# A change to a kernel

A Trainium2 kernel in raw Bass. Each change is traced through the code before it is run; then its result is given, and at the end why.

## The inputs

From the reference program:

~~~python
D_MODEL = 1024
BATCH = 1
SEQ = 256
DEPTH = 4
N_MIXERS = 3
CHUNK = 64
LN_EPS = 1e-5
RMS_EPS = 1e-6
L2_EPS = 1e-6
DN_ALPHA = (2 * DEPTH) ** 0.25
DN_BETA = (8 * DEPTH) ** -0.25
D_FF = ((8 * D_MODEL + 3 * 256 - 1) // (3 * 256)) * 256
GDN_DK = 128
GDN_DV = 128
GDN_HEADS = D_MODEL // GDN_DK
GDN_KEY = GDN_HEADS * GDN_DK
GDN_VAL = GDN_HEADS * GDN_DV
GDN_CONV = 4
GDN_QKV = 2 * GDN_KEY + GDN_VAL
GDN_IN = GDN_QKV + GDN_VAL + 2 * GDN_HEADS
HGRN_DK = 128
HGRN_HEADS = D_MODEL // HGRN_DK
HGRN_DV = D_MODEL // HGRN_HEADS
HGRN_IN = 4 * D_MODEL
GLA_HEADS = 4
GLA_KEY = D_MODEL // 2
GLA_DK = GLA_KEY // GLA_HEADS
GLA_VAL = D_MODEL
GLA_DV = GLA_VAL // GLA_HEADS
GLA_RANK = 16
GLA_TAU = 16.0
GLA_IN = 2 * GLA_KEY + 2 * GLA_VAL + GLA_RANK
N_GDN = (DEPTH + 2) // 3
N_HGRN = (DEPTH + 1) // 3
N_GLA = DEPTH // 3
F32 = jnp.float32
DEPTH_2 = 2
GROUP_WIDTH = D_MODEL // 4
HEAD_DIM = 64
N_HEADS_GROUP = GROUP_WIDTH // HEAD_DIM
D_MIX = 4 * GROUP_WIDTH
MOBA_TOPK = 3
def setup_inputs(seed=0):
    out = dict(first_inputs(seed))
    for name, value in second_inputs(seed + 1).items():
        if name != "x":
            out[name + "_2"] = value
    return out
def setup_inputs(seed=0):
    import zlib
    import numpy as np
    out = dict(_drawn_inputs(seed))
    spreads = {}
    factors = {'gdn_norm_w': 7.412,
     'hgrn_lb_logits': 8.0,
     'hgrn_norm_w': 8.0,
     'gla_b_gk': 6.282,
     'gla_norm_w': 8.0,
     'ssm_conv_b_2': 4.29,
     'ffn_conv_b_2': 3.595}
    for name, (base, spread) in spreads.items():
        noise = np.random.default_rng([zlib.crc32(name.encode()), seed]).standard_normal(out[name].shape)
        drawn = base * np.exp(spread * noise) if base else spread * noise
        out[name] = __import__('jax').numpy.asarray(drawn.astype(out[name].dtype))
    for name, factor in factors.items():
        out[name] = (out[name] * factor).astype(out[name].dtype)
    return out
~~~

## The kernel

This version passes the check below. Parts that the changes do not touch are left out, as marked.

~~~python
from contextlib import ExitStack
import numpy as np
import concourse.bass as bass
from concourse import mybir
F32 = mybir.dt.float32
F32R = mybir.dt.float32r
I32 = mybir.dt.int32
U32 = mybir.dt.uint32
ACT = mybir.ActivationFunctionType
ALU = mybir.AluOpType
AX = mybir.AxisListType
P = 128
T = 256
D = 1024
KT = D // P
DEPTH = 4
DN_ALPHA = (2 * DEPTH) ** 0.25
F_TILES = 2816 // P
F_STEPS = F_TILES // 2
F_PAIRS = (F_STEPS - 5) // 2
RING = 6
HI = 3
EXTRA = HI
SLOT = 2048
HALF = 128
ALL = slice(0, T)
HALF2 = HALF // 2
TRI = 3 * HALF
TWO_PI = [6.28125, 0.0019350051879882812]
TWO_PI.append(float(2 * np.pi - sum(TWO_PI)))
# ... lines 31 to 36 stand in the diff
        self.strides = {}
        self.written = None
    def restart(self):
        self.loop = None
        self.written = self.written is not None
class Signal:
    def __init__(self, book, sem, name):
        self.book, self.sem, self.name, self.n = book, sem, name, 0
        self.base = None
    def _value(self):
        loop = self.book.loop
        if loop is None:
            return self.n
        if self.base is None or self.base[0] is not loop:
            self.base = (loop, self.n)
            loop.signals.append((self, self.n))
        stride = self.book.strides.get((loop.name, self.name), 0)
        return self.n + loop.i * stride if stride else self.n
    def tick(self, *key):
        self._value()
        self.n += 1
        loop = self.book.loop
        if key:
            self.book.marks[(self.name,) + key] = (self.n, loop and loop.name)
        return self.sem, 1
    def name_also(self, *key):
        self.book.marks[(self.name,) + key] = (self.n, None)
    def at(self, *key, ago=0):
        n, name = self.book.marks[(self.name,) + key] if self.book.written else \
            self.book.marks.get((self.name,) + key, (1, None))
        if name is not None:
            stride = self.book.strides.get((name, self.name), 0)
            loop = self.book.loop
            if loop is not None and loop.name == name:
                return self.sem, (n - ago * stride) + loop.i * stride
            n += stride * (self.book.strides.get((name, "count"), 1) - 1)
        return self.sem, n
    def now(self):
        return self.sem, self._value()
class Loop:
    def __init__(self, book, eng, name, count):
        self.book, self.eng, self.name, self.count = book, eng, name, count
    def __enter__(self):
        self.signals = []
        self.fori = self.eng.Fori(0, self.count)
        self.i = self.fori.__enter__()
        self.book.loop = self
# ... lines 84 to 92 left out
class Psum:
# ... lines 94 to 104 left out
    def bank(self, *key):
        return self.banks[self.where[key][0]]
    def release(self, signal, *key):
        self.book.marks[("free",) + self.where[key]] = signal.sem, signal.n
N_QK, N_CONV = 8, 12
def units_in(kind):
# ... lines 111 to 114 left out
    elif kind == "hgrn":
# ... lines 116 to 143 left out
def build(nc, A, out, book, layers=len(CHAIN)):
    book.restart()
    with ExitStack() as ctx:
# ... lines 147 to 162 left out
        mats = sb("mats", [P, 16, TRI])
# ... lines 164 to 185 left out
        level = sb("level", [P, 7, P])
# ... lines 187 to 199 left out
        at = mats[:, 8:16, :]
# ... lines 201 to 213 left out
        own = flat(at)[:, 0:16 * P].rearrange("p (h t n) -> p h t n", t=2, n=P)
        across = flat(at)[:, 16 * P:24 * P].rearrange("p (h n) -> p h n", n=P)
# ... lines 216 to 244 left out
        blocks = (slice(0, HALF2), slice(HALF2, HALF))
# ... lines 246 to 257 left out
        def block_ratio(lv, heads):
            n = heads * T >> lv
            flat_ = ratio[:, 0:n] if lv == 0 else flat(ct)[:, heads * T - 2 * n:heads * T - n]
            return flat_.rearrange("p (h n two) -> p h n two", h=heads, two=2)
# ... lines 262 to 282 left out
        pe_gla, act_gla, dve_gla, pool_gla = map(signal, ("pe_gla", "act_gla", "dve_gla", "pool_gla"))
# ... lines 284 to 287 left out
        psum = Psum(book, banks, out_stored)
# ... lines 289 to 294 left out
        for layer, (kind, _) in enumerate(CHAIN[:layers]):
# ... lines 296 to 366 left out
        def _(pe):
# ... lines 368 to 441 left out
            def stay_awake(n, bank=None):
# ... lines 443 to 448 left out
                psum.release(pe_filler, "filler", fillers)
# ... lines 450 to 489 left out
            def out_project(layer):
                nonlocal unit
                act_sig, dve_sig = {"gdn": (act_gdn, dve_gdn), "four": (act_four, dve_four)}\
                    .get(CHAIN[layer][0], (act_gla, dve_gla))
                heads = mixed_order(layer)
                def ready(kh, t, c):
                    if t or c:
                        return {}
                    return {"high_ready": act_sig.at("mixed hi", layer, heads[kh]), "low_ready": dve_sig.at("mixed lo", layer, heads[kh])}
# ... lines 499 to 566 left out
                    def run():
                        for t in range(2):
                            pe.wait_ge(*dve_ffn.at("hidden", layer, key, t))
                            for j in range(2):
                                m = nc.tensor.transpose(banks[6][:, j * T + t * HALF:j * T + (t + 1) * HALF],
                                                        hidt[:, t, j * P:(j + 1) * P], ident[:, :])
                        m.then_inc(*pe_ffn.tick("hidden T", layer, key))
# ... lines 574 to 647 left out
            def causal(b, k, q):
# ... lines 649 to 659 left out
            def gdn(layer):
# ... lines 661 to 666 left out
                for g in range(4):
                    b = psum.claim(pe, "v", layer, g)
                    pe.wait_ge(*act_proj.at("conv", layer, 11))
                    t, h0 = g // 2, 4 * (g % 2)
                    for j in range(4):
                        m = nc.tensor.transpose(b[:, j * P:(j + 1) * P],
                                                pj[:, 16 + h0 + j, t * HALF:(t + 1) * HALF], ident[:, :])
# ... lines 674 to 687 left out
                stay_awake(FILL["masked"])
                for g in (0, 2, 1, 3):
                    gdn_transpose(layer, g)
                for lv in range(1, 7):
                    for g in range(4):
                        b = psum.claim(pe, "cx", layer, lv, g)
                        if lv < 6:
                            pe.wait_ge(*pool_gdn.at("masked", layer, lv, g))
                        pe.wait_ge(*(act_gdn.at("X", layer, g) if lv == 1 else dve_gdn.at("X", layer, lv - 1, g)))
                        for j in range(4 * g, 4 * g + 4):
                            cols_of = slice((j % 4) * HALF2, (j % 4 + 1) * HALF2)
                            if lv < 6:
                                for r in blocks:
# ... lines 701 to 741 left out
            def gdn_scores(layer, h):
                pe.wait_ge(*dve_gdn.at("kbeta", layer, h))
                b = psum.claim(pe, "kk", layer, h)
                causal(b, pj[:, 8 + h, :], sq[:, h, :]).then_inc(*pe_gdn.tick("kk", layer, h))
                b = psum.claim(pe, "qk", layer, h)
                causal(b, pj[:, 8 + h, :], pj[:, h, :]).then_inc(*pe_gdn.tick("qk", layer, h))
            def gdn_transpose(layer, g):
                b = psum.claim(pe, "transposed", layer, g)
                pe.wait_ge(*dve_gdn.at("XT", layer, 0, g))
                for j in range(4 * g, 4 * g + 4):
                    for r in blocks:
# ... lines 753 to 755 left out
            def gdn_correct(layer, lv, g):
# ... lines 757 to 760 left out
                for j in range(4 * g, 4 * g + 4):
# ... lines 762 to 766 left out
                    for left, right, c in ((transposed(j), cx[:, j, :], c), (cx[:, j, :], transposed(j), c + T)):
                        for r in blocks:
# ... lines 769 to 772 left out
                pe.wait_ge(*act_sig.at("o2", layer, g))
                if both:
                    nc.tensor.matmul(b[:, 0:T], ones[:, :], sq[:, 2 * g, :], start=True, stop=False)
                    m = nc.tensor.matmul(b[:, 0:T], ones[:, :], sq[:, 2 * g + 1, :], start=False, stop=True)
                else:
                    m = nc.tensor.matmul(b[:, :], ones[:, :], two(sq, g), start=True, stop=True)
                m.then_inc(*pe_sig.tick("o2", layer, g))
            def gla_gates(layer):
                pe.wait_ge(*act_proj.at("gk", layer))
                pe.wait_ge(gk_loaded, 16)
                for g in range(2):
                    b = psum.claim(pe, "gk", layer, g)
                    for j in range(2):
                        m = nc.tensor.matmul(b[:, j * T:(j + 1) * T], wgk2[:, (2 * g + j) * P:(2 * g + j + 1) * P],
                                             rows[0:16, 4, :], start=True, stop=True)
                    m.then_inc(*pe_gla.tick("gk", layer, g))
            def gla(layer, kind):
                heads = 8 if kind == "hgrn" else 4
                q = pj[:, 0:heads, :]
                k = yb_t[:, 0:8, :] if kind == "hgrn" else pj[:, 4:8, :]
                pe.wait_ge(*act_proj.at("q", layer, 6 if kind == "hgrn" else 2))
                pe.wait_ge(*act_gla.at("k", layer))
                for g in range(heads // 2):
                    b = psum.claim(pe, "diagonal", layer, g)
                    for j in range(4):
                        h, t = 2 * g + j // 2, slice((j % 2) * HALF, (j % 2 + 1) * HALF)
                        m = nc.tensor.matmul(b[:, j * P:(j + 1) * P], k[:, h, t], q[:, h, t], start=True, stop=True)
                    m.then_inc(*pe_gla.tick("diagonal", layer, g))
                pe.wait_ge(*dve_gla.at("q decayed", layer))
                for lv in range(8):
                    for g in range(2):
                        if lv:
                            pe.wait_ge(*dve_gla.at("grown", layer, lv - 1, g))
                        if lv == 7:
                            b = psum.claim(pe, "level", layer, lv, g)
                            for j in range(heads // 2):
                                h = g * heads // 2 + j
                                m = nc.tensor.matmul(b[:, j * P:(j + 1) * P], k[:, h, 0:HALF], qd[:, h, HALF:T],
                                                     start=True, stop=True)
                            m.then_inc(*pe_gla.tick("level", layer, lv, g))
                            continue
                        for n in range(heads // 4):
                            b = psum.claim(pe, "level", layer, lv, g, n)
                            for j in range(4):
                                h, t = g * heads // 2 + 2 * n + j // 2, slice((j % 2) * HALF, (j % 2 + 1) * HALF)
                                m = nc.tensor.matmul(b[:, j * P:(j + 1) * P], k[:, h, t], qd[:, h, t], start=True, stop=True)
                            m.then_inc(*pe_gla.tick("level", layer, lv, g, n))
# ... lines 820 to 826 stand in the diff
                        nc.tensor.matmul(b[:, c0:c0 + HALF], v0, own[:, h, 0, :], start=True, stop=True, skip_group_check=True)
                        nc.tensor.matmul(b[:, c1:c1 + HALF], v0, across[:, h, :], start=True, stop=False, skip_group_check=True)
                        m = nc.tensor.matmul(b[:, c1:c1 + HALF], v1, own[:, h, 1, :], start=False, stop=True, skip_group_check=True)
                    m.then_inc(*pe_gla.tick("o", layer, g))
                    if g:
                        head_norm(layer, g - 1, act_gla, pe_gla, kind == "gla")
                head_norm(layer, 3, act_gla, pe_gla, kind == "gla")
            def four(layer):
                b = psum.claim(pe, "c2", layer)
                pe.wait_ge(*act_four.at("csq", layer))
                nc.tensor.matmul(b[:, 0:T], ones[:, :], sq[:, 0, :], start=True, stop=False)
                nc.tensor.matmul(b[:, 0:T], ones[0:64, :], sq[0:64, 1, :], start=False, stop=True)
                nc.tensor.matmul(b[:, T:2 * T], ones[:, :], sq[:, 2, :], start=True, stop=True)\
                    .then_inc(*pe_four.tick("c2", layer))
                norm_sums(layer, 0)
                norm_sums(layer, 1)
                pe.wait_ge(mla_loaded, 48 * (layer - DEPTH + 1))
                pe.wait_ge(*dve_four.at("cn", layer))
                cq0, cq1, ckv = pj[:, 6, :], pj[0:64, 7, :], pj[:, 8, :]
                for g in range(2):
                    b = psum.claim(pe, "mlaq", layer, g)
                    for j in range(2):
                        c = (2 * g + j) * 96
                        nc.tensor.matmul(b[0:96, j * T:(j + 1) * T], mlaw[:, c:c + 96], cq0, start=True, stop=False)
                        m = nc.tensor.matmul(b[0:96, j * T:(j + 1) * T], mlaw[0:64, 384 + c:384 + c + 96], cq1,
                                             start=False, stop=True)
                    m.then_inc(*pe_four.tick("mlaq", layer, g))
                for g in range(2):
                    b = psum.claim(pe, "mlak", layer, g)
                    for j in range(2):
                        c = 768 + (2 * g + j) * 128
                        m = nc.tensor.matmul(b[0:64, j * T:(j + 1) * T], mlaw[:, c:c + 64], ckv, start=True, stop=True)
                    m.then_inc(*pe_four.tick("mlak", layer, g))
                b = psum.claim(pe, "mlav", layer)
                wv = mlaw[:, 768:1280].rearrange("p (h a) -> p h a", h=4)[:, :, 64:128]
                for t in range(2):
                    m = nc.tensor.matmul(b[:, t * T:(t + 1) * T].rearrange("p (h a) -> p h a", h=4),
                                         ckv[:, t * HALF:(t + 1) * HALF], wv, start=True, stop=True)
                m.then_inc(*pe_four.tick("mlav", layer))
                for r in range(2, 6):
                    norm_sums(layer, r)
                b = psum.claim(pe, "tok", layer)
                pe.wait_ge(*dve_four.at("rows", layer))
                for j in range(4):
                    row = rows[0:4, j % 2, (j // 2) * HALF:(j // 2 + 1) * HALF]
                    m = nc.tensor.transpose(b[:, j * 8:j * 8 + 4], row, ident[0:4, 0:4])
                m.then_inc(*pe_four.tick("tok", layer))
# ... lines 874 to 879 left out
                for g in range(2):
# ... lines 881 to 887 left out
                    causal(b, pj[r, 20, :], pj[r, 21, :]).then_inc(*pe_four.tick("bc", layer, g))
# ... lines 889 to 899 left out
                for h in range(4):
                    b = psum.claim(pe, "z", layer, h)
                    r = slice(64 * (h % 2), 64 * (h % 2) + 64)
                    causal(b, pj[r, 12 + h // 2, :], pj[r, 10 + h // 2, :]).then_inc(*pe_four.tick("z", layer, h))
# ... lines 904 to 942 left out
                for m in (0, 1, 3, 2):
                    b = psum.claim(pe, "o", layer, m)
                    pe.wait_ge(*(act_four if m < 3 else dve_four).at("causal", layer, m))
# ... lines 946 to 985 left out
        def _(sp):
# ... lines 987 to 1017 left out
            for layer, (kind, l) in enumerate(CHAIN[:layers]):
                w_in, w_out = {"gdn": ("gdn_w_in", "gdn_w_out"), "hgrn": ("hgrn_w_in", "hgrn_w_out"),
# ... lines 1020 to 1059 left out
                mixer = {"gdn": (pe_gdn, 3), "four": (pe_four, 2)}.get(kind, (pe_gla, 3))
# ... lines 1061 to 1084 left out
        def _(pool):
# ... lines 1086 to 1120 left out
            for lv in range(7):
                h = 1 << lv
                m = level[:, lv, :].rearrange("p (n a c) -> p n a c", a=2, c=h)
# ... lines 1124 to 1145 left out
            for layer, (kind, _) in enumerate(CHAIN[:layers]):
# ... lines 1147 to 1154 left out
                for lv in range(6):
                    for q in (0, 2, 1, 3) if lv == 0 else range(4):
                        pool.wait_ge(*(act_gdn.at("blocks", layer, q) if lv == 0 else
                                       dve_gdn.at("XT", layer, 0, q) if lv == 1 else pe_gdn.at("cx", layer, lv - 1, q)))
                        g.tensor_tensor(lb_masked[:, 4 * q:4 * q + 4, :], lb[:, 4 * q:4 * q + 4, :],
                                        level64[:, lv:lv + 1, :].to_broadcast([P, 4, HALF2]), ALU.mult)\
                            .then_inc(*pool_gdn.tick("masked", layer, lv, q))
        @block.scalar
        def _(act):
            def run(sig, out_, in_, func, *key, **kw):
                nc.scalar.activation(out_, in_, func, **kw).then_inc(*sig.tick(*key))
            def log_exp_tables():
                nc.scalar.preload_act_table_set("natural_log_exp_and_others")
            def rstd(sig, dst, bank_ap, bank_key, scale, eps, *key, bias=None):
                run(sig, dst, bank_ap, ACT.Ln, scale=scale, bias=const[0:dst.shape[0], eps:eps + 1])
                if bank_key:
                    psum.release(sig, *bank_key)
# ... lines 1172 to 1180 left out
            def params_to_columns():
                for g in range(3):
                    act.wait_ge(*pe_setup.at("params", g))
                    w = min(512, PT_TILES * P - 512 * g)
                    run(act_setup, params[:, 512 * g:512 * g + w], psum.bank("params", g)[:, 0:w], ACT.Copy, "params", g)
                    psum.release(act_setup, "params", g)
            def rows_high(n, t, c):
                act.wait_ge(*pe_norm.at("xT", n, t, c))
                run(act_norm, xh[:, 4 * c:4 * c + 4, t * HALF:(t + 1) * HALF],
                    psum.bank("xT", n, t, c)[:, :].rearrange("p (k n) -> p k n", k=4), ACT.Copy, "x hi", n, t, c)
            unit = 0
            def cast(count=1, i=None):
                nonlocal unit
                for u in order[unit:unit + count]:
                    if hi_by[u] == "act":
# ... lines 1196 to 1199 left out
                        nc.scalar.activation(high_part(u)[:, 0:n], ring[:, u % RING, 0:n], ACT.Copy).then_inc(*act_hi.tick())
                unit += count
            def project(layer, kind, l):
                for n, (c0, w, how, name, idx) in enumerate(units_in(kind)):
# ... lines 1204 to 1208 left out
                    if how == "tok1":
                        act.wait_ge(*pe_unit.at("unit", layer, n))
                        for t in range(2):
                            b = psum.bank("proj", layer, n - 1, t)[:, :]
                            if name == "v":
                                run(s, vb[:, t, CHUNK * idx:CHUNK * (idx + 1)], b, ACT.Copy, "v", layer, idx)
                            else:
                                run(s, vb[:, t, :].rearrange("p (a n) -> p a n", a=2)[:, :, 0:T], b.rearrange("p (a n) -> p a n", a=2),
                                    ACT.Copy, "vv", layer, idx)
                            psum.release(s, "proj", layer, n - 1, t)
# ... lines 1219 to 1238 left out
                    if name == "ba":
                        run(s, rows[0:8, 2:4, :].rearrange("p a n -> p (a n)"), b[0:8, :], ACT.Copy, "ba", layer)
                    elif name == "gate":
                        run(s, pj2(24 + idx), b[:, :], ACT.Silu, "gate", layer, idx)
                    elif name == "f":
                        run(s, pj2(8 + idx), b[:, :], ACT.Copy, "f", layer, idx)
                    elif name == "qsilu":
                        run(s, pj2(idx), b[:, :], ACT.Silu, "q", layer, idx)
                    elif name == "gk":
                        run(s, rows[0:16, 4, :], b[0:16, 0:T], ACT.Copy, "gk", layer)
                    elif name == "qscaled":
                        run(s, pj2(idx), b[:, :], ACT.Copy, "q", layer, idx, scale=128.0 ** -0.5)
                    elif name == "k":
                        run(s, pj2(4 + idx), b[:, :], ACT.Copy, "k", layer, idx)
                    elif name == "dt":
                        run(s, rows[0:4, 2, :], b[0:4, 0:T], ACT.Copy, "dt", layer)
                    elif name == "plain":
                        run(s, pj2(idx), b[:, :], ACT.Copy, "plain", layer, idx)
                    elif name == "cq":
                        run(s, pj[:, 6, :], b[:, 0:T], ACT.Copy)
                        run(s, pj[0:64, 7, :], b[0:64, T:2 * T], ACT.Copy, "cq", layer)
                    elif name == "ckv":
                        run(s, pj[:, 8, :], b[:, 0:T], ACT.Copy)
                        run(s, yb_t[64:96, 4:8, :], b[64:96, T:2 * T].rearrange("p (a n) -> p a n", a=1).to_broadcast([32, 4, T]),
                            ACT.Copy, "ckv", layer)
                    elif name == "z":
                        run(s, pj2(16), b[:, :], ACT.Silu, "z", layer)
                    psum.release(s, *key)
# ... lines 1267 to 1271 left out
                    if kind in ("hgrn", "gla") and (name, idx) in (("f", 6), ("k", 2)):
# ... lines 1273 to 1311 left out
            def ffn(layer):
                def step(par_, key, i=None):
# ... lines 1314 to 1319 left out
                    run(act_ffn, flat(hid_hi[:, par_]), banks[6][:, :], ACT.Copy, "hidden hi", layer, key)
# ... lines 1321 to 1363 left out
            def head_norms(layer, sig, pe_sig, dve_sig, both, inv_dv, **kw):
# ... lines 1365 to 1368 left out
                def high(g):
                    act.wait_ge(*dve_sig.at("mixed", layer, g))
                    run(sig, two(xh, g), two(y, g), ACT.Copy, "mixed hi", layer, g)
# ... lines 1372 to 1401 left out
            def gdn(layer, l):
                s = act_gdn
                def diagonal_blocks(g):
                    t0, h0 = (g // 2) * T, 4 * (g % 2)
                    act.wait_ge(*dve_gdn.at("lt", layer, h0 + 3))
                    for r in blocks:
                        run(s, lb[r, 4 * g:4 * g + 4, :], lt[r, h0:h0 + 4, t0 + r.start:t0 + r.stop], ACT.Copy, "blocks", layer, g)
# ... lines 1409 to 1415 left out
                for g in (0, 2, 1, 3):
                    act.wait_ge(*pe_gdn.at("transposed", layer, g))
                    run(s, group(g, 0), psum.bank("transposed", layer, g)[:, 0:T], ACT.Copy, "X", layer, g)
                    psum.release(s, "transposed", layer, g)
                for lv in range(1, 7):
                    for g in range(4):
                        act.wait_ge(*pe_gdn.at("cx", layer, lv, g))
                        rows_of = slice(0 if lv < 6 else HALF2, HALF)
                        run(s, flat(cx[rows_of, 4 * g:4 * g + 4, :]), psum.bank("cx", layer, lv, g)[rows_of, 0:T], ACT.Copy,
                            "cx", layer, lv, g)
                        psum.release(s, "cx", layer, lv, g)
                for what, t in (("u0", 0), ("u1", 1)):
                    for g in range(2):
                        act.wait_ge(*pe_gdn.at(what, layer, g))
                        run(s, four_tiles(ct, 2 * t + g), psum.bank(what, layer, g)[:, :], ACT.Copy, what, layer, g)
                        psum.release(s, what, layer, g)
                    if what == "u0":
                        cast()
                head_norms(layer, s, pe_gdn, dve_gdn, False, 1.0 / 128)
            def gla_decays(layer, kind):
                s = act_gla
                heads = 8 if kind == "hgrn" else 4
                n = heads * T
                if kind == "hgrn":
                    act.wait_ge(*dve_gla.at("logits", layer))
                    run(s, flat(lbs[:, 0:4]), flat(lbs[:, 0:4]), ACT.Exp, "exp logits", layer)
                    act.wait_ge(*dve_gla.at("bounds", layer))
                    run(s, lbs[:, 7, :], lbs[:, 7, :], ACT.Ln, "log bounds", layer)
                else:
                    for g in range(2):
                        act.wait_ge(*pe_gla.at("gk", layer, g))
                        b = psum.bank("gk", layer, g)
                        for j in range(2):
                            c = 2 * g + j
                            run(s, pj[:, 8 + c, :], b[:, j * T:(j + 1) * T], ACT.Identity, "gk", layer, g,
                                bias=par(PT_MISC * P + R_BGK + c))
                        psum.release(s, "gk", layer, g)
                f = flat(pj[:, 8:8 + heads, :])
                act.wait_ge(*(act_proj.at("f", layer, 6) if kind == "hgrn" else s.now()))
                run(s, flat(ct)[:, 0:n], f, ACT.Abs)
                act.wait_ge(*s.now())
                run(s, flat(ct)[:, 0:n], flat(ct)[:, 0:n], ACT.Exp, scale=-1.0)
                act.wait_ge(*s.now())
                run(s, flat(sq)[:, 0:n], flat(ct)[:, 0:n], ACT.Ln, "log1p f", layer, bias=1.0)
                act.wait_ge(*dve_gla.at("log sigma", layer))
                if kind == "hgrn":
                    run(s, flat(sq), ratio, ACT.Exp, "sigma", layer)
                    act.wait_ge(*dve_gla.at("log k", layer))
                    act.wait_ge(*s.now())
                    for h in range(8):
                        run(s, yb_t[:, h, :], ct_t[:, h, :], ACT.Exp, "k", layer, bias=lbs[:, 7, h:h + 1])
# ... lines 1467 to 1474 stand in the diff
                    head_norms(layer, act_gla, pe_gla, dve_gla, True, 1.0 / 256)
            def four(layer, l):
                s = act_four
                run(s, flat(sq[:, 0:3, :])[:, 0:T], pj[:, 6, :], ACT.Square)
                run(s, sq[0:64, 1, :], pj[0:64, 7, :], ACT.Square)
                run(s, sq[:, 2, :], pj[:, 8, :], ACT.Square, "csq", layer)
                for r in range(2):
                    run(s, nsq(r), pj2(2 * r), ACT.Square, "n2", layer, r)
                act.wait_ge(*dve_four.at("dt + bias", layer))
                log1p_exp(s, rows[0:4, 3, :], rows[0:4, 2, :], "log1p dt", layer)
                run(s, head[0:4, 6:7], hssm[0:4, l:l + 1], ACT.Exp, "a", layer)
                act.wait_ge(*pe_four.at("c2", layer))
                b = psum.bank("c2", layer)
                rstd(s, stat[:, 3, 0:T], b[:, 0:T], None, 1.0 / 192, C_RMS_EPS, "c rstd", layer, 0)
                rstd(s, stat[:, 3, T:2 * T], b[:, T:2 * T], ("c2", layer), 1.0 / 128, C_RMS_EPS, "c rstd", layer, 1)
                for r in range(2):
                    act.wait_ge(*pe_four.at("n2", layer, r))
                    rstd(s, stat[:, r, :], psum.bank("n2", layer, r)[:, :], ("n2", layer, r), 1.0 / 64, C_RMS_EPS,
                         "rstd", layer, "n", r)
                for g in range(2):
                    act.wait_ge(*pe_four.at("mlaq", layer, g))
                    run(s, yb_t[0:96, 2 * g:2 * g + 2, :].rearrange("p a n -> p (a n)"),
                        psum.bank("mlaq", layer, g)[0:96, :], ACT.Copy, "mlaq", layer, g)
                    psum.release(s, "mlaq", layer, g)
                for g in range(2):
                    act.wait_ge(*pe_four.at("mlak", layer, g))
                    run(s, yb_t[0:64, 4 + 2 * g:6 + 2 * g, :].rearrange("p a n -> p (a n)"),
                        psum.bank("mlak", layer, g)[0:64, :], ACT.Copy, "mlak", layer, g)
                    psum.release(s, "mlak", layer, g)
                act.wait_ge(*pe_four.at("mlav", layer))
                run(s, vb[:, :, T:2 * T], psum.bank("mlav", layer)[:, :].rearrange("p (t n) -> p t n", t=2), ACT.Copy,
                    "mlav", layer)
                psum.release(s, "mlav", layer)
                for r in range(2, 6):
                    act.wait_ge(*s.at("mlaq" if r < 4 else "mlak", layer, r % 2))
                    run(s, nsq(r)[0:96, :], flat(yb_t[:, 2 * (r - 2):2 * (r - 2) + 2, :])[0:96, :], ACT.Square, "n2", layer, r)
                for r in range(2, 6):
                    act.wait_ge(*pe_four.at("n2", layer, r))
                    act.wait_ge(*(dve_four.at("cn", layer) if r < 4 else dve_four.at("roped in", layer, r - 4)))
                    rstd(s, stat[0:96, r % 4, :], psum.bank("n2", layer, r)[0:96, :], ("n2", layer, r), 1.0 / 96, C_RMS_EPS,
                         "rstd", layer, "n", r)
                for h in range(4):
                    act.wait_ge(*dve_four.at("difference", layer, h))
                    run(s, at[:, h, :], at[:, h, :], ACT.Exp, "decay", layer, h)
                act.wait_ge(*dve_four.at("causal", layer, 3))
                def weights(h):
                    act.wait_ge(*dve_four.at("log a", layer, h))
                    run(s, at2[:, h, :], sb_t[:, h, :], ACT.Exp, "causal", layer, 2)
                for n in range(8 + 4):
                    if n < 8:
# ... lines 1525 to 1531 left out
                        psum.release(s, "score", layer, n)
# ... lines 1533 to 1538 left out
                    if n >= 4:
# ... lines 1540 to 1542 left out
                        run(s, at[:, n, :], b[:, 0:TRI], ACT.Copy, "causal", layer, n // 4)
                        psum.release(s, "probs", layer, n)
# ... lines 1545 to 1554 left out
                def high(m):
                    act.wait_ge(*dve_four.at("mixed", layer, m))
                    run(s, two(xh, m), two(y, m), ACT.Copy, "mixed hi", layer, m)
# ... lines 1558 to 1590 left out
        def _(dve):
# ... lines 1592 to 1637 left out
            def setup():
# ... lines 1639 to 1643 left out
                for r in blocks:
                    v.tensor_copy(ident64[r, :], ident[r, r]).then_inc(*s.tick())
                    v.tensor_copy(level64[r, :, :], level[r, 0:6, r]).then_inc(*s.tick())
# ... lines 1647 to 1673 left out
            def project(layer, kind, l):
                for n, (c0, w, how, name, idx) in enumerate(units_in(kind)):
                    if kind in ("hgrn", "gla"):
# ... lines 1677 to 1697 left out
                    psum.release(dve_conv, "proj", layer, n)
            def residual(n, key, scale, t, c):
# ... lines 1700 to 1710 left out
                psum.release(dve_norm, *where)
            def low_rows(n, t, c):
# ... lines 1713 to 1716 left out
                psum.release(dve_norm, "xT", n, t, c)
# ... lines 1718 to 1778 left out
            def ffn(layer, l):
# ... lines 1780 to 1824 left out
                for b in range(4, 8):
                    psum.release(s, "ffn", layer, b)
            def head_norms(layer, sig, act_sig, pe_sig, both, w_col, w_step):
                dve.wait_ge(*act_proj.at("gate", layer, 6))
                split()
                for g in range(4):
# ... lines 1831 to 1835 left out
                    psum.release(sig, "o", layer, g)
# ... lines 1837 to 1870 left out
            def gdn(layer, l):
# ... lines 1872 to 1875 left out
                psum.release(s, "tok", layer)
                dve.wait_ge(*s.now())
                for g in range(4):
                    t, h0 = g // 2, 4 * (g % 2)
                    dve.wait_ge(*pe_gdn.at("v", layer, g))
                    tt(s, vb[:, t, h0 * P:(h0 + 4) * P].rearrange("p (h n) -> p h n", h=4),
                       psum.bank("v", layer, g)[:, :].rearrange("p (h n) -> p h n", h=4),
                       cols[:, 2 * t + 1, h0:h0 + 4].rearrange("p (h n) -> p h n", n=1).to_broadcast([P, 4, P]), ALU.mult,
                       "vb", layer)
                    psum.release(s, "v", layer, g)
                def scores(h):
# ... lines 1887 to 1889 left out
                    psum.release(s, "kk", layer, h)
                    dve.wait_ge(*pe_gdn.at("qk", layer, h))
                    tt(s, at[:, h, :], psum.bank("qk", layer, h)[:, 0:TRI], dec[:, h % 2, :], ALU.mult)
                    psum.release(s, "qk", layer, h)
                def first_inverse(g):
                    dve.wait_ge(*pool_gdn.at("masked", layer, 0, g))
                    tt(s, xx[:, g, 1, :, :], ident64[:, :].rearrange("p (a n) -> p a n", a=1).to_broadcast([P, 4, HALF2]),
                       lb_masked[:, 4 * g:4 * g + 4, :], ALU.subtract, "XT", layer, 0, g)
                for h in range(8):
# ... lines 1899 to 1905 left out
                    psum.release(s, "bcast", layer, h)
                    if h:
                        scores(h - 1)
                    if h >= 6:
                        first_inverse(2 * (h - 6))
                scores(7)
                for g in (1, 3):
                    first_inverse(g)
                for lv in range(1, 7):
                    for g in range(4):
# ... lines 1916 to 1920 left out
                        elif lv == 5:
                            tt(s, group(g, 0), group(g, 0), b[:, 0:T], ALU.subtract, "X", layer, lv, g)
                            for r in blocks:
# ... lines 1924 to 1928 left out
                        psum.release(s, "z", layer, lv, g)
                for g in range(2):
# ... lines 1931 to 1933 left out
                    psum.release(s, "lu", layer, g)
                split()
                head_norms(layer, s, act_gdn, pe_gdn, False, PT_MISC * P + R_GDN + l, 0)
            def gla(layer, kind, l):
                s = dve_gla
                heads = 8 if kind == "hgrn" else 4
                n = heads * T
                f = flat(pj[:, 8:8 + heads, :])
                q = pj[:, 0:heads, :]
                kk = yb_t if kind == "hgrn" else pj[:, 4:8, :]
# ... lines 1944 to 1946 left out
                due(5 if kind == "hgrn" else 4)
                if kind == "hgrn":
# ... lines 1949 to 1956 left out
                    dve.wait_ge(*act_gla.at("exp logits", layer))
# ... lines 1958 to 1975 left out
                else:
                    dve.wait_ge(*act_gla.at("gk", layer, 1))
                due()
                dve.wait_ge(*act_gla.at("log1p f", layer))
                stt(s, ratio[:, 0:n], f, 0.0, flat(sq)[:, 0:n], ALU.min, ALU.subtract, "log sigma", layer)
                dve.wait_ge(*s.now())
                if kind == "hgrn":
                    tt(s, flat(ct), ratio, f, ALU.subtract, "log k", layer)
                    due(2)
                    dve.wait_ge(*s.now())
                    dve.wait_ge(*act_gla.at("sigma", layer))
                    for h in range(8):
                        ts(s, ratio[:, h * T:(h + 1) * T], sq[:, h, :], lbs[:, 5, h:h + 1], ALU.mult, lbs[:, 4, h:h + 1], ALU.add)
                dve.wait_ge(*act_gla.at("sigma", layer))
                dve.wait_ge(*act_gla.at("k", layer))
                due()
                for lv in range(6):
                    w = block_ratio(lv, heads)
                    dve.wait_ge(*s.now())
                    tt(s, block_ratio(lv + 1, heads).rearrange("p h n two -> p h (n two)"), w[:, :, :, 0], w[:, :, :, 1], ALU.mult)
                    if lv < 2:
                        due()
                dve.wait_ge(*act_proj.at("q", layer, 6 if kind == "hgrn" else 2))
                tt(s, flat(qd)[:, 0:n], flat(q), ratio[:, 0:n], ALU.mult, "q decayed", layer)
                due(len(units_in(kind)))
                hg = heads // 2
                def diagonal():
                    m = ident[:, :].rearrange("p (a n) -> p a n", a=1).to_broadcast([P, 4, P])
                    for g in range(hg):
                        dve.wait_ge(*pe_gla.at("diagonal", layer, g))
                        tt(s, own[:, 2 * g:2 * g + 2, :, :].rearrange("p h t n -> p (h t) n"),
                           psum.bank("diagonal", layer, g)[:, :].rearrange("p (a n) -> p a n", a=4), m, ALU.mult, "diagonal", layer)
                        psum.release(s, "diagonal", layer, g)
                def grown(lv, g):
                    of, w = slice(g * hg, (g + 1) * hg), block_ratio(lv, heads)
                    if lv < 6:
                        kg, qg, wk, wq = kk[:, of, :], qd[:, of, :], w[:, of, :, 1], w[:, of, :, 0]
                    else:
                        kg, qg, wk, wq = kk[:, of, 0:HALF], qd[:, of, HALF:T], w[:, of, 0:1, 1], w[:, of, 1:2, 0]
                    for x, by, which in ((kg, wk, 0), (qg, wq, 1)):
                        x = halves(x, lv, which)
                        tt(s, x, x, by.rearrange("p h (n a) -> p h n a", a=1).to_broadcast(list(x.shape)), ALU.mult, "grown", layer, lv, g)
                def masked(lv, g):
                    c = 1 << lv
                    m = halves(level[:, lv:lv + 1, :].bitcast(U32), lv, 1).to_broadcast([P, 4, HALF2 // c, c])
                    for n in range(hg // 2):
                        h0 = g * hg + 2 * n
                        to = own[:, h0:h0 + 2, :, :].rearrange("p h t n -> p (h t) n")
                        scores = psum.bank("level", layer, lv, g, n)[:, :].rearrange("p (a n) -> p a n", a=4)
                        v.copy_predicated(halves(to, lv, 1), m, halves(scores, lv, 1)).then_inc(*s.tick("masked", layer, lv, g))
                        psum.release(s, "level", layer, lv, g, n)
                dve.wait_ge(*pe_unit.at("unit", layer, len(units_in(kind)) - 1))
                diagonal()
                for lv in range(7):
# ... lines 2030 to 2046 stand in the diff
            def four(layer, l):
                s = dve_four
                dve.wait_ge(*act_proj.at("dt", layer))
                ts(s, rows[0:4, 2, :], rows[0:4, 2, :], hssm[0:4, 2 + l:3 + l], ALU.add, None, None, "dt + bias", layer)
                dve.wait_ge(*act_four.at("log1p dt", layer))
                stt(s, rows[0:4, 1, :], rows[0:4, 2, :], 0.0, rows[0:4, 3, :], ALU.max, ALU.add)
                dve.wait_ge(*act_four.at("a", layer))
                dve.wait_ge(*s.now())
                ts(s, rows[0:4, 2, :], rows[0:4, 1, :], head[0:4, 6:7], ALU.mult, -1.0, ALU.mult)
                dve.wait_ge(*s.now())
                scan(s, rows[0:4, 0, :], rows[0:4, 2, :], "rows", layer)
                dve.wait_ge(*act_four.at("c rstd", layer, 0))
                stt(s, pj[:, 6, :], pj[:, 6, :], par(PT_MISC * P + R_QG0 + l), stat[:, 3, 0:T], ALU.mult, ALU.mult)
                stt(s, pj[0:64, 7, :], pj[0:64, 7, :], params[0:64, PT_MISC * P + R_QG1 + l:PT_MISC * P + R_QG1 + l + 1],
                    stat[0:64, 3, 0:T], ALU.mult, ALU.mult)
                dve.wait_ge(*act_four.at("c rstd", layer, 1))
                stt(s, pj[:, 8, :], pj[:, 8, :], par(PT_MISC * P + R_KVG + l), stat[:, 3, T:2 * T], ALU.mult, ALU.mult,
                    "cn", layer)
                def pair(r):
                    if r < 2:
                        return P, pj2(2 * r), two(sq, r), pj2(2 * r)
                    q = flat(yb_t[:, 2 * (r - 2):2 * (r - 2) + 2, :])[0:96, :]
                    return 96, q, two(xn, r - 2)[0:96, :], q
                for r in range(6):
                    n, q, o, _ = pair(r)
                    dve.wait_ge(*act_four.at("rstd", layer, "n", r))
                    g = PT_MISC * P + (R_MOBAG + 2 * l + r if r < 2 else R_MLAG + 2 * l + (r - 2) // 2)
                    stt(s, o, q, params[0:n, g:g + 1], stat[0:n, r % 4, :], ALU.mult, ALU.mult, "roped in", layer, r)
                dve.wait_ge(*pe_four.at("tok", layer))
                v.tensor_copy(cols[:, 0:4, 0:4], psum.bank("tok", layer)[:, 0:32].rearrange("p (a h) -> p a h", a=4)[:, :, 0:4])\
                    .then_inc(*s.tick())
                psum.release(s, "tok", layer)
                dve.wait_ge(*s.now())
                dve.wait_ge(*pe_four.at("xtok", layer))
                for t in range(2):
                    tt(s, vb[:, t, 3 * T:4 * T].rearrange("p (h n) -> p h n", h=4),
                       psum.bank("xtok", layer)[:, t * T:(t + 1) * T].rearrange("p (h n) -> p h n", h=4),
                       cols[:, 2 * t + 1, 0:4].rearrange("p (h n) -> p h n", n=1).to_broadcast([P, 4, 64]), ALU.mult)
                psum.release(s, "xtok", layer)
                for g in range(2):
                    dve.wait_ge(*pe_four.at("bcast", layer, g))
                    b = psum.bank("bcast", layer, g)
                    for j in range(2):
                        h = 2 * g + j
                        stt(s, at[:, h, 0:T], b[:, j * T:(j + 1) * T], cols[:, 0, h:h + 1], imask[:, 0:T], ALU.subtract, ALU.min)
                        stt(s, at[:, h, T:TRI], b[:, j * T + HALF:(j + 1) * T], cols[:, 2, h:h + 1], imask[:, T:TRI], ALU.subtract, ALU.min,
                            "difference", layer, h)
                    psum.release(s, "bcast", layer, g)
                for h in range(4):
                    dve.wait_ge(*act_four.at("decay", layer, h))
                    dve.wait_ge(*pe_four.at("bc", layer, h // 2))
                    tt(s, at2[:, 4 + h, :], psum.bank("bc", layer, h // 2)[:, 0:TRI], at[:, h, :], ALU.mult, "causal", layer, 3)
                    if h % 2:
                        psum.release(s, "bc", layer, h // 2)
                def rope(r):
# ... lines 2102 to 2108 left out
                    psum.release(s, "rot", layer, r)
# ... lines 2110 to 2115 left out
                for h in range(4):
# ... lines 2117 to 2119 left out
                    psum.release(s, "z", layer, h)
                def log_weights(h):
# ... lines 2122 to 2124 left out
                    psum.release(s, "tail", layer, h)
# ... lines 2126 to 2158 left out
                psum.release(s, "o", layer, 3)
# ... lines 2160 to 2163 left out
                for n, m in enumerate(order):
# ... lines 2165 to 2170 left out
                    if m < 3:
                        psum.release(s, "o", layer, m)
# ... lines 2173 to 2228 left out
~~~

## The check

Each version is built for the chip and then run in the instruction-level simulator with its race detector on. The run must end, and the outputs must be finite and agree with the reference within bounds. A version can fail by a data race, a semaphore race, a deadlock, NaN or inf, wrong values, a read of memory that it has not written, or a refusal by the build. The simulator fills memory that was never written with NaN and refuses most reads of bytes that still belong to an earlier tile. The race detector takes semaphore waits and drains, with what follows from them, as order. Queue order serves between TensorE's matmuls and transposes, except in the row-tile case below; on another engine it does not order a compute instruction's write after an earlier compute instruction's read, whatever the distance. It also counts as data races, when nothing orders them, two engines on one PSUM bank and 32-partition quadrant, reads included; two matmuls from different row tiles of one tiling mode into one bank and quadrant; and two Pool instructions in which different Q7 cores both read or both write the same 16 partitions, the cores being counted from each operand's start partition. A wait on an engine's compute instruction covers its earlier compute instructions. Most reads of SBUF or PSUM bytes last written under another tensor's name are refused, padding included.

## Change 1, to the kernel above

~~~diff
--- before.py
+++ after.py
@@ -31,6 +31,7 @@
 CHAIN = [("gdn", 0), ("hgrn", 0), ("gla", 0), ("gdn", 1), ("four", 0), ("four", 1)]
 FILL = {"mixed": 9, "gdn": 5, "c2": 7, "kbeta": 5, "masked": 4, "softmax": 2}
 CHUNK = 4 * P
+WHOLE_BLOCKS = 4
 class Book:
     def __init__(self):
         self.marks = {}
@@ -820,7 +821,8 @@
                 psum.next = 4
                 for g in range(4):
                     b = psum.claim(pe, "o", layer, g)
-                    pe.wait_ge(*dve_gla.at("causal", layer, g // 2))
+                    pe.wait_ge(*dve_gla.at("masked", layer, WHOLE_BLOCKS - 1, g // 2))
+                    pe.wait_ge(*act_gla.at("causal", layer, g // 2))
                     for j in (2 * g, 2 * g + 1):
                         h, v0, v1 = j if kind == "hgrn" else j // 2, vb[:, 0, j * P:(j + 1) * P], vb[:, 1, j * P:(j + 1) * P]
                         c0, c1 = ((2 * (j % 2) + t) * HALF for t in range(2))
@@ -1467,8 +1469,28 @@
                 else:
                     run(s, ratio[:, 0:n], ratio[:, 0:n], ACT.Exp, "sigma", layer, scale=1.0 / 16)
                     run(s, const[:, 6:7], const[:, 0:1], ACT.Copy, "k", layer)
+            def block_copies(layer, heads):
+                s, hg = act_gla, heads // 2
+                act.wait_ge(*dve_gla.at("diagonal", layer))
+                for lv in range(WHOLE_BLOCKS, 7):
+                    c = 1 << lv
+                    for g in range(2):
+                        for n in range(hg // 2):
+                            h0 = g * hg + 2 * n
+                            act.wait_ge(*pe_gla.at("level", layer, lv, g, n))
+                            scores = psum.bank("level", layer, lv, g, n)[:, :].rearrange("p (a n) -> p a n", a=4)
+                            for r in range(0, P, 2 * c):
+                                to = own[r:r + c, h0:h0 + 2, :, r + c:r + 2 * c].rearrange("p h t n -> p (h t) n")
+                                run(s, to, scores[r:r + c, :, r + c:r + 2 * c], ACT.Copy, "blocks", layer, lv, g)
+                            psum.release(s, "level", layer, lv, g, n)
+                for g in range(2):
+                    act.wait_ge(*pe_gla.at("level", layer, 7, g))
+                    run(s, across[:, g * hg:(g + 1) * hg, :],
+                        psum.bank("level", layer, 7, g)[:, 0:hg * P].rearrange("p (h n) -> p h n", h=hg), ACT.Copy, "causal", layer, g)
+                    psum.release(s, "level", layer, 7, g)
             def gla(layer, kind, l):
                 cast()
+                block_copies(layer, 8 if kind == "hgrn" else 4)
                 if kind == "hgrn":
                     head_norms(layer, act_gla, pe_gla, dve_gla, False, 1.0 / 128 ** 2, bias=const[:, C_QSCALE:C_QSCALE + 1])
                 else:
@@ -2030,17 +2052,12 @@
                     for g in range(2):
                         dve.wait_ge(*pe_gla.at("level", layer, lv, g, hg // 2 - 1))
                         if lv:
-                            dve.wait_ge(*s.at("masked", layer, lv - 1, g))
+                            dve.wait_ge(*s.at("masked" if lv <= WHOLE_BLOCKS else "grown", layer, lv - 1, g))
                         else:
                             dve.wait_ge(*s.now())
                         grown(lv, g)
-                        masked(lv, g)
-                for g in range(2):
-                    dve.wait_ge(*pe_gla.at("level", layer, 7, g))
-                    v.tensor_copy(across[:, g * hg:(g + 1) * hg, :],
-                                  psum.bank("level", layer, 7, g)[:, 0:hg * P].rearrange("p (h n) -> p h n", h=hg))\
-                        .then_inc(*s.tick("causal", layer, g))
-                    psum.release(s, "level", layer, 7, g)
+                        if lv < WHOLE_BLOCKS:
+                            masked(lv, g)
                 split()
                 head_norms(layer, s, act_gla, pe_gla, kind == "gla", PT_MISC * P + (R_HGRN if kind == "hgrn" else R_GLA),
                            kind == "gla")
~~~

### Trace

1. The hunks in order.
 - The constant `WHOLE_BLOCKS = 4` is added.
 - PE, `o` stage: the wait on DVE's `causal` becomes DVE `masked` at level 3 plus ACT `causal`, both for half `g // 2`.
 - ACT: new `block_copies` reads the PSUM level banks for lv 4..7, writes `own` and `across`, ticks `act_gla`, and releases the banks. It is called after `cast()` in `gla`.
 - DVE: `masked(lv, g)` runs only for lv 0..3, the wait before `grown` changes name for lv 5 and 6, and the `across` copies go.

2. Shapes and legality of the ACT copies. At lv 4, c = 16 and r is 0, 32, 64, 96, giving partitions r..r+15. At lv 5, c = 32 and r is 0, 64. At lv 6, c = 64 and r = 0. Starts are only 0, 32, 64 or 96. The destination `own[r:r + c, h0:h0 + 2, :, r + c:r + 2 * c]` has h stride 256 and t stride 128, so `(h t)` merges into 4 runs of c columns. The source is 4 by c from a 512-column bank. ScalarE may read PSUM in fp32 and write SBUF. Both shapes match.

3. Do these blocks equal what the predicated copy wrote? The old code copied the second half of each 2c column group under the `level` mask. For lv 4 the block is rows r..r+15 against columns r+16..r+31, earlier keys against later queries in one group of 32. The mask is built in omitted lines, but its view `(n a c)` with `a=2` and the name fit that block. Elsewhere `own` holds `diagonal`'s product with `ident`, which writes every column. The values agree with the old form if the mask is that block.

4. Does `diagonal` reach every head before ACT writes? `tick` stores the latest count under one key `("diagonal", layer)`, and `at` gives the last of hg ticks: 4 for hgrn, 2 for gla. ACT's first wait covers all diagonal writes. That pair is ordered.

5. PE's new waits. For g = 0, 1 it needs `masked` (layer, 3, 0), and for g = 2, 3 (layer, 3, 1). Each mark exists because DVE still runs `masked` for lv 3. ACT's `causal` for half 0 comes after all of ACT's block writes, and a wait on it covers earlier ACT instructions. So `own` and `across` are complete before the `o` matmuls.

6. DVE's chain without `masked` at high levels. At lv 4 it waits `masked` 3; at lv 5, `grown` 4; at lv 6, `grown` 5. Each names the previous update of the same half's `kk` and `qd`. The wait on `pe_gla.at("level", layer, lv, g, hg // 2 - 1)` precedes the in-place multiply, so the matmuls have read their operands. No race arises there.

7. Deadlock? PE level lv needs `grown` lv-1 from DVE; DVE's `grown` lv needs PE level lv; ACT needs PE level lv and releases its banks in PE's claim order. DVE no longer waits on ACT inside the loop. At lv 7 ACT waits for PE's level 7, which needs `grown` 6 only. No cycle appears in the printed lines.

8. PSUM sharing. Banks of lv 0..3 are read by DVE, those of lv 4..7 by ACT. `psum.release(s, ...)` records `act_gla` at its current count after the final copy of each bank, so the claimer's wait covers all copies of that bank. One bank never has both readers in the same claim. Omitted `claim` lines hold the wait itself.

9. Two engines now write `own`. Which DVE writes precede ACT's first block at lv 4? ACT waits on `pe_gla.at("level", layer, 4, 0, 0)`. PE, before that matmul, runs `pe.wait_ge(*dve_gla.at("grown", layer, lv - 1, g))`, that is `grown` (3, 0). DVE's order at lv 3, half 0 is:
 - `grown(3, 0)`, ticking `grown`;
 - `masked(3, 0)`, the `copy_predicated` into `own`.
 The wait covers work up to `grown(3, 0)`, including `masked` (2, 0) and (2, 1). It does not cover `masked(3, 0)`, which comes later.

10. Do the addresses meet? `masked(3, 0)` has c = 8 and the destination `halves(to, 3, 1)`: all 128 partitions, columns 8..15, 24..31, 40..47 and so on. ACT at lv 4, r = 0 writes partitions 0..15, columns 16..31. Partitions 0..15, columns 24..31 of the same heads lie in both write patterns. The mask should be true for columns 24..31 only on partitions 16..23, so the truly changed elements would differ, but the operand named by the instruction contains the shared bytes. Its mask does not shrink the access pattern.

11. Could bank reuse supply the missing order? In gla heads = 4 and hg = 2, so each level claims 2 banks, one per half. `level` (4, 0, 0) would be ordered after `masked(3, 0)` by its bank only with a ring of two; the code names banks such as 6 and loops over 4..7, so the ring is wider. With 8 banks in turn it reuses the bank from lv 0. In hgrn there are 4 claims per level, and 8 in turn lead back to lv 2. Lines of `claim` are omitted, yet no printed wait gives the order.

12. Other paths to order. ACT's `diagonal` wait is older. ACT never waits on `dve_gla` `masked`. PE's wait on `masked` 3 stands only before `o`, after ACT has written. The same gap repeats for half 1: `level` (4, 1) needs `grown` (3, 1), issued before `masked(3, 1)`. From lv 5 the gap closes: `grown` (4, 0) follows `masked(3, 1)` on DVE, and PE's lv 5 waits on it.

13. `across`: DVE gives it up and ACT writes it after level 7. Earlier DVE writes into `at` at these columns have PE reads that precede this layer's level matmuls. That closes.

14. Forecast: the unordered pair is DVE's level-3 `copy_predicated` and ACT's level-4 block copy in `own`, present in both halves. It is a missing dependence rather than a timing accident, so a detector working on access patterns reports it. The values would probably come out right, so a race comes before any wrong output. The remaining doubt is whether the detector looks through the predicate and counts only the elements written.

Verdict before the run: it fails with a data race (chance of passing: 22 in 100).

### Result

The version failed with a data race.

~~~text
RaceCondition: Single-core race (core 0)
WRITE(mats) without proper synchronization with prior op WRITE(mats) which is DVE instruction #481, but this WRITE is only synchronized with DVE instructions through #480.
Prior Instruction I-17827 : DVE CopyPredicated out=[dt.float32@mats_set+3080:[[6144, 128], [16, 32], [1, 8]]] in=[dt.uint32@level_set+392:[[896, 128], [0, 4], [16, 8], [1, 8]], dt.float32@bank0_set+8:[[512, 128], [16, 32], [1, 8]]]  update:S[dve_gla]++1
Current Instruction I-15119 : ACT Activation wait:S[pe_gla]>=21 out=[dt.float32@mats_set+3088:[[6144, 16], [128, 4], [1, 16]]] in=[dt.float32@bank4_set+16:[[512, 16], [128, 4], [1, 16]], 0, 1, 0] func=ActivationFunctionType.Copy  update:S[act_gla]++1
~~~

## Trying a fix

Step 9 found this: ACT's `pe_gla`>=21 is hgrn's level (4, 0, 0), reaching DVE only through #480, the end of `grown(3, 0)`; #481 is `masked(3, 0)`, writing `own`. One wait on `masked` (3, 1), replacing `diagonal`'s, covers both halves and every earlier DVE write.

~~~diff
--- before.py
+++ after.py
@@ -1472,5 +1472,5 @@
             def block_copies(layer, heads):
                 s, hg = act_gla, heads // 2
-                act.wait_ge(*dve_gla.at("diagonal", layer))
+                act.wait_ge(*dve_gla.at("masked", layer, WHOLE_BLOCKS - 1, 1))
                 for lv in range(WHOLE_BLOCKS, 7):
                     c = 1 << lv
~~~

The `masked` (3, 1) mark holds its last tick, so the wait covers all predicated copies and `diagonal`. Those need PE's level 3, whose banks DVE itself releases, so no printed line closes a cycle with ACT's later releases. The remaining risk is a second fault hidden behind the first: DVE no longer waits for level 7 before `split()` and `head_norms`, whose bodies are partly left out. Their own waits likely suffice. Chance of passing: 86 in 100.

The patched version passed the check.

The run confirms the patched version under the check; it was not run on a chip. The wait cures the fault in both halves but adds more order than needed: half 0's level-4 copies now wait for `masked` (3, 1), which writes other heads, when `masked` (3, 0) would be enough for them. The forecast's "likely suffice" about `split()` and `head_norms` guessed at left-out lines; the pass raised no fault there.

## Why change 1 failed

The deciding rule is that an operand's whole access pattern counts, whatever the mask selects; the message gives the overlapping patterns, not the values of the mask. Before the change, DVE alone wrote these blocks, and its wait on the same half's `masked` of the level below stood before each next write. Chip harm is unclear: by the likely mask (its construction is left out) the shared bytes are unselected, and what the copy does to them was not tried.

The trace in hindsight. The forecast was right, by the right cause: steps 9 and 10 decided it. If the left-out mask is the likely one, the result settles step 14's doubt: the predicate does not shrink the counted write.

Step 6 is false in "Each names the previous update of the same half's `kk` and `qd`": at level 4 the wait names `masked` 3, which writes `own`; it covers `grown` 3 only as earlier DVE work. Step 7 is false in "DVE no longer waits on ACT inside the loop": the old loop had no such wait in its printed lines either. Its "which needs `grown` 6 only" is too narrow: PE also claims a bank there, and with eight banks in turn hgrn's was last released by ACT at level 5.

Step 11 rested on a guess about the ring, step 8 on the left-out `claim`, step 13 on left-out code for prior readers, and step 3 on a left-out mask. Bank0 for level 3 and bank4 for level 4, four claims apart, agree with step 11's eight-bank reading. The patched version's pass bears out the missing wait as the fault, and no deadlock appeared, as step 7 expected.

To carry over. When some levels of an in-place update move to another engine, check that each moved write is ordered, by a wait or by what follows from one, after every earlier remaining write whose bytes it meets; a wait on the matmul feeding it need not give that order. For this check, compare full access patterns, ignoring any predicate mask.
